# Transformer forward pass with SSD mixing, several attention kinds and feed-forward layers

A Trainium2 kernel in Tile, and a series of changes to it. Each change is traced through the code, then its result is given.

The kernel is unrolled in Python over 256 tokens and 1024 features, with activations mostly feature-major. `chunk` streams each weight piece, 128 rows of at most 1024 columns, through the SP DMA queue into a `raw` tile. ScalarE rounds that tile to an F32R high part and VectorE subtracts to form the low part, so `mm_a` and `mm_b` multiply as three products that accumulate in PSUM. PSUM is shared out as four `acc`, two `up` and two `ms` banks, while SBUF tiles rotate through tagged slots such as `t1`, `t2` and `c4`. Tile derives every semaphore from the tile accesses and holds a slot until all accessors of its tile are done.

## The inputs

The reference program's inputs, by name, type and shape:

~~~text
x: float32 [1, 256, 1024]
mem: float32 [1, 256, 1024]
norm_mix_g: float32 [1, 1024]
w_in: float32 [1, 1024, 2824]
conv_w: float32 [1, 4, 768]
conv_b: float32 [1, 768]
dt_bias: float32 [1, 8]
a_log: float32 [1, 8]
d_skip: float32 [1, 8]
ssd_norm_g: float32 [1, 512]
sb_norm_g: float32 [1, 512]
w_out: float32 [1, 1024, 1024]
norm_xa_g: float32 [1, 1024]
norm_mem_g: float32 [1, 1024]
w_xq: float32 [1, 1024, 512]
w_xk: float32 [1, 1024, 512]
w_xv: float32 [1, 1024, 512]
w_xo: float32 [1, 512, 1024]
norm_ff_g: float32 [1, 1024]
w_ff1: float32 [1, 1024, 4096]
w_ff2: float32 [1, 4096, 1024]
final_g: float32 [1024]
mix_norm_g_2: float32 [2, 1024]
ffn_norm_g_2: float32 [2, 1024]
conv_w_pw1_2: float32 [1, 1024, 2048]
conv_b_pw1_2: float32 [1, 2048]
conv_w_dw_2: float32 [1, 31, 1024]
conv_b_dw_2: float32 [1, 1024]
conv_ln_g_2: float32 [1, 1024]
conv_ln_b_2: float32 [1, 1024]
conv_w_pw2_2: float32 [1, 1024, 1024]
conv_b_pw2_2: float32 [1, 1024]
nsa_w_in_2: float32 [1, 1024, 2608]
nsa_q_norm_2: float32 [1, 64]
nsa_kc_norm_2: float32 [1, 64]
nsa_ks_norm_2: float32 [1, 64]
nsa_kw_norm_2: float32 [1, 64]
nsa_pe_k_2: float32 [1, 32, 64]
nsa_pe_v_2: float32 [1, 32, 64]
nsa_ck_w1_2: float32 [1, 2048, 256]
nsa_ck_w2_2: float32 [1, 256, 64]
nsa_cv_w1_2: float32 [1, 2048, 256]
nsa_cv_w2_2: float32 [1, 256, 64]
nsa_w_out_2: float32 [1, 1024, 1024]
ffn_w_up_2: float32 [2, 1024, 5632]
ffn_w_dw_2: float32 [2, 3, 2816]
ffn_b_dw_2: float32 [2, 2816]
ffn_w_down_2: float32 [2, 2816, 1024]
~~~

## The kernel

This version passes the check below. Parts that the changes do not touch are left out, as marked.

~~~python
import math
from contextlib import ExitStack
import numpy as np
import concourse.bass as bass
import concourse.tile as tile
from concourse import mybir
from concourse._compat import with_exitstack
F32 = mybir.dt.float32
F32R = mybir.dt.float32r
BF = mybir.dt.bfloat16
AF = mybir.ActivationFunctionType
ALU = mybir.AluOpType
AX = mybir.AxisListType
P = 128
T = 256
D = 1024
ND = 8
NF1 = 32
NF2 = 22
EPS1 = 1e-5
EPS2 = 1e-6
NEG = -1e30
# ... lines 23 to 25 left out
PW_ORDER = (0, 1, 2, 4, 3, 6, 5, 7)
PW_PE = {2: 31, 3: 31, 5: 31, 7: 24}
def _up(w, c0=0, c1=None, cols=None):
    s = w[:, c0:c1] if cols is None else w[:, cols]
    k, n = s.shape
    return s.reshape(k // P, P, n).transpose(1, 0, 2).reshape(P, -1)
def _down(w, k, rows=None):
    return w[k * P:(k + 1) * P] if rows is None else w[rows]
def _pair_heads(i):
    gp, r = divmod(i, 4)
    return (2 * gp) * 4 + r, (2 * gp + 1) * 4 + r
def _pair_cols(i):
    e, o = _pair_heads(i)
    return list(range(64 * e, 64 * e + 64)) + list(range(64 * o, 64 * o + 64))
def _plan():
    p = []
    def add(key, width, f):
        p.append((key, width, f))
    def ups(key, name, c0, n, lay=0):
        for j in range(n):
            add((key, j), 1024, lambda I, j=j: _up(I[name][lay], c0 + P * j, c0 + P * j + P))
    def rows(key, name, c0, n):
        for j in range(2 * n):
            c, k = c0 + 256 * (j // 2), 512 * (j % 2)
            add((key, j), 1024, lambda I, c=c, k=k: _up(I[name][0][k:k + 512], c, c + 256))
    def downs(key, name, ks, lay=0):
        for j in ks:
            add((key, j), 1024, lambda I, j=j: _down(I[name][lay], j))
# ... lines 54 to 70 left out
    downs("ff2", "w_ff2", (NF1 - 2, NF1 - 1))
    def both(key, name, lay, j, n):
        ups2 = ((key, 2 * j), P * j), ((key, 2 * j + 1), n + P * j)
        for k, c in ups2:
            add(k, 1024, lambda I, c=c: _up(I[name][lay], c, c + P))
    def ffn(lay):
        for j in range(NF2 // 2):
            for i in (2 * j, 2 * j + 1):
                both("up%d" % lay, "ffn_w_up_2", lay, i, NF2 * P)
            if j:
                downs("dn%d" % lay, "ffn_w_down_2", (2 * j - 2, 2 * j - 1), lay)
        downs("dn%d" % lay, "ffn_w_down_2", (NF2 - 2, NF2 - 1), lay)
# ... lines 83 to 85 left out
    ffn(0)
    def nin(j, key):
        ups(key, "nsa_w_in_2", 1024 + 256 * j, 2)
    def ncm(key, name):
        for j in range(4):
            add((key, j), 1024, lambda I, j=j: _up(I[name][0][512 * j:512 * j + 512]))
# ... lines 92 to 101 left out
_PLAN = _plan()
def _col(v, n):
    return np.ascontiguousarray(np.asarray(v).reshape(n, P).T)
def _taps(w, n):
    k = w.shape[0]
    return w.T.reshape(n, P, k).transpose(1, 0, 2).reshape(P, n * k)
def _top(v, n):
    out = np.zeros((P, n), v.dtype)
    out[:v.shape[0]] = v.reshape(-1, n)
    return out
def _pe(v):
    return v.reshape(16, 2, 64).transpose(1, 2, 0).reshape(P, 16)
def _w2(w):
    return w.reshape(2, P, 64).transpose(1, 0, 2)
_VECS = [
# ... lines 117 to 138 left out
    ("g_q", 1, lambda I: _col(np.tile(I["nsa_q_norm_2"].reshape(64), 2), 1)),
    ("g_kc", 1, lambda I: _col(np.tile(I["nsa_kc_norm_2"].reshape(64), 2), 1)),
    ("g_ks", 1, lambda I: _col(np.tile(I["nsa_ks_norm_2"].reshape(64), 2), 1)),
    ("g_kw", 1, lambda I: _col(np.tile(I["nsa_kw_norm_2"].reshape(64), 2), 1)),
# ... lines 143 to 147 left out
    ("b_dw1", 22, lambda I: _col(I["ffn_b_dw_2"][1], 22)),
    ("ck_w2", 256, lambda I: np.concatenate([_w2(I["nsa_ck_w2_2"][0])] * 2, axis=2).reshape(P, 256)),
    ("cv_w2", 128, lambda I: _w2(I["nsa_cv_w2_2"][0]).reshape(P, 128)),
]
def _offsets(items):
    o, out = 0, {}
    for name, n, *_ in items:
        out[name] = (o, n)
        o += n
    return out, o
_VOFF, _VN = _offsets(_VECS)
_CONS = [("ident", P), ("ones", P), ("eps", 4), ("strict", P), ("tri", P), ("negtri", P), ("negone", P), ("sbmask", P),
         ("blk", P), ("rot", P), ("cos", T), ("sin", T), ("cmask", P), ("cmpadd", 64), ("cmpmul", 64)]
_COFF, _CN = _offsets(_CONS)
def _constants():
    i = np.arange(P)[:, None]
    j = np.arange(P)[None, :]
    c = {}
    c["ident"] = i == j
    c["ones"] = np.ones((P, P))
    c["eps"] = np.broadcast_to(np.array([EPS1, EPS2, 1.0, EPS1 * EPS2]), (P, 4))
    c["strict"] = i > j
    c["tri"] = i <= j
    c["negtri"] = -1.0 * (i >= j)
    c["negone"] = -np.ones((P, P))
    c["sbmask"] = np.where(i < j, 0.0, NEG)
    c["blk"] = np.where(i // 64 == j // 64, 1.0 / 64, 0.0)
    rot = np.zeros((P, P))
    for b in (0, 64):
        for d in range(8):
            rot[b + d + 8, b + d] = -1.0
            rot[b + d, b + d + 8] = 1.0
    c["rot"] = rot
    inv = np.float32(500000.0) ** (-np.arange(8, dtype=np.float32) * np.float32(2.0 / 16))
    ang = np.arange(T, dtype=np.float32)[None, :] * inv[:, None]
    cos, sin = np.ones((P, T), np.float32), np.zeros((P, T), np.float32)
    for b in (0, 64):
        for d in range(16):
            cos[b + d] = np.cos(ang[d % 8])
            sin[b + d] = np.sin(ang[d % 8])
    c["cos"], c["sin"] = cos, sin
    c["cmask"] = np.where(j <= i, 0.0, NEG)
    n = np.arange(32)[None, None, :]
    q = np.arange(P)[:, None, None] + P * np.arange(2)[None, :, None]
    ok = (n < 15) & (16 * n + 31 <= q)
    c["cmpadd"] = np.where(ok, 0.0, NEG).reshape(P, 64)
    c["cmpmul"] = ok.astype(np.float32).reshape(P, 64)
    return np.concatenate([np.asarray(c[n], np.float32) for n, _ in _CONS], axis=1)
class W:
    def __init__(self, hi, lo):
        self.h, self.l = hi, lo
@with_exitstack
def kernel_body(ctx: ExitStack, tc: tile.TileContext, x: bass.AP, mem: bass.AP, stream: bass.AP,
                           vecs: bass.AP, cons: bass.AP, out: bass.AP, upto=None):
    nc = tc.nc
    cpool = ctx.enter_context(tc.tile_pool(name="cpool", bufs=1))
    wpool = ctx.enter_context(tc.tile_pool(name="wpool", bufs=1))
    apool = ctx.enter_context(tc.tile_pool(name="apool", bufs=1))
    spool = ctx.enter_context(tc.tile_pool(name="spool", bufs=2))
    psum = ctx.enter_context(tc.tile_pool(name="psum", bufs=1, space=bass.MemoryType.PSUM))
    act, dve, pool, pe = nc.scalar, nc.vector, nc.gpsimd, nc.tensor
    def acc_bank(shape, name):
        return psum.tile(shape, F32, tag="acc", name=name, bufs=4)
    def up_bank(shape, name):
        return psum.tile(shape, F32, tag="up", name=name, bufs=2)
    def ms_bank(shape, name):
        return psum.tile(shape, F32, tag="ms", name=name, bufs=2)
    def mm(ps, l, r, start, stop, **kw):
        pe.matmul(ps, l, r, start=start, stop=stop, skip_group_check=True, **kw)
    ct = cpool.tile([P, _CN], F32, name="ct")
    vt = cpool.tile([P, _VN], F32, name="vt")
    first = _COFF["strict"][0]
    nc.sync.dma_start(ct[:, :first], cons[:, :first])
    nc.sync.dma_start(vt[:, :16], vecs[:, :16])
    def load_tokens(src, eng):
        v = src.rearrange("o (t p) d -> p (o t) d", p=P)
        ts = []
        for j in range(4):
            t = spool.tile([P, 2, 256], F32, tag="t2", name="xin", bufs=NT2)
            eng.dma_start(t, v[:, :, 256 * j:256 * j + 256])
            ts.append(t)
        return ts
    mem_in = load_tokens(mem, nc.sync)
    def con(name):
        o, n = _COFF[name]
        return ct[:, o:o + n]
    def vec(name, j=0, n=1):
        o = _VOFF[name][0]
        return vt[:, o + j:o + j + n]
    ident, ones = con("ident"), con("ones")
    eps1, eps2, one, eps12 = (con("eps")[:, i:i + 1] for i in range(4))
    offs, o = {}, 0
    for key, width, _ in _PLAN:
        offs[key] = (o, width)
        o += P * width
    def chunk(key, n):
        off, width = offs[key]
        raw = wpool.tile([P, 1024], F32, tag="raw", name="raw", bufs=5)
        nc.sync.dma_start(raw[:, :width], stream[off:off + P * width].rearrange("(p c) -> p c", p=P))
        hi = wpool.tile([P, 1024], F32R, tag="hi", name="hi", bufs=7)
        lo = wpool.tile([P, 1024], F32R, tag="lo", name="lo", bufs=7)
        act.activation(hi[:, :width], raw[:, :width], AF.Copy)
        dve.tensor_sub(lo[:, :width], raw[:, :width], hi[:, :width].bitcast(F32))
        return W(hi[:, :width].rearrange("p (k n) -> p k n", n=n), lo[:, :width].rearrange("p (k n) -> p k n", n=n))
    def mm_b(ps, w, kt, c, xs, kx, start, stop):
        mm(ps, w.h[:, kt, c], xs.h[:, kx, :], start, False)
        mm(ps, w.h[:, kt, c], xs.l[:, kx, :], False, False)
        mm(ps, w.l[:, kt, c], xs.h[:, kx, :], False, stop)
    def mm_a(ps, xs, kx, t, w, kt, c, start, stop):
        mm(ps, xs.h[:, kx, t], w.h[:, kt, c], start, False)
        mm(ps, xs.h[:, kx, t], w.l[:, kt, c], False, False)
        mm(ps, xs.l[:, kx, t], w.h[:, kt, c], False, stop)
    def up_pair(key, j, xs, mid=None):
        ps = up_bank([P, 2, T], "ps_" + key)
        for i in range(2):
            if i and mid:
                mid()
            w = chunk((key, 2 * j + i), P)
            for kt in range(ND):
                mm_b(ps[:, i, :], w, kt, slice(None), xs, kt, kt == 0 and i == 0, kt == ND - 1)
        return ps
    tables = {"set": None, "load": None, "users": []}
    LNEXP, SILU, SIGMOID = "natural_log_exp_and_others", "silu_and_others", "sigmoid_and_others"
    def after(a, b):
        tc.add_manual_dep(a.ins, b.ins.name, mybir.DependencyInfo(mybir.DependencyClass.NoSync,
                                                                  mybir.DependencyReason.DATA), reason="table")
    def fn(dst, src, func, **kw):
        name = {AF.Silu: SILU, AF.Sigmoid: SIGMOID}.get(func, LNEXP)
        if tables["set"] != name:
            load = act.preload_act_table_set(name)
            for i in tables["users"]:
                after(load, i)
            tables.update(set=name, load=load, users=[])
        i = act.activation(dst, src, func, **kw)
        after(i, tables["load"])
        tables["users"].append(i)
    class Acc:
        def __init__(self, name):
            self.b = [acc_bank([P, 2, T], name + str(i)) for i in range(4)]
            self.first = True
        def part(self, b, ws, xs, kx, last):
            for i in range(2):
                o = 2 * b + i
                for kt in range(2):
                    mm_b(self.b[b][:, i, :], ws[kt], 0, slice(P * o, P * o + P), xs, kx + kt,
                         self.first and not last and kt == 0 and i == 0, last and kt == 1)
        def add(self, key, xs, kx, ws=None):
            ws = ws or [chunk((key[0], key[1] + kt), D) for kt in range(2)]
            for b in range(4):
                self.part(b, ws, xs, kx, False)
            self.first = False
        def last(self, key, xa, ka, xb, kb):
            ws = [chunk((key[0], key[1] + kt), D) for kt in range(4)]
            for b, k in ((0, 0), (1, 0), (2, 0), (0, 1), (3, 0), (1, 1), (2, 1), (3, 1)):
                self.part(b, ws[2 * k:2 * k + 2], (xa, xb)[k], (ka, kb)[k], k == 1)
    def split(xs, sl, src, wide=True):
        act.activation(xs.h[sl], src, AF.Copy)
        dve.tensor_sub(xs.l[sl], src, xs.h[sl].bitcast(F32))
    def pair_tile(name, n=ND, bufs=1, tag=None):
        return W(apool.tile([P, n, T], F32R, tag=(tag or name) + "h", name=name + "h", bufs=bufs),
                 apool.tile([P, n, T], F32R, tag=(tag or name) + "l", name=name + "l", bufs=bufs))
    def u_tile():
        t = apool.tile([P, 2, 2, T], F32R, tag="c4", name="us", bufs=NC4)
        return W(t[:, 0], t[:, 1])
    def rs_of(ss, n, eps, name, rows=P):
        r = spool.tile([P, T], F32, tag="rs", name=name, bufs=3)
        fn(r[:rows], ss[:rows], AF.Ln, bias=eps[:rows], scale=1.0 / n)
        fn(r[:rows], r[:rows], AF.Exp, scale=-0.5)
        return r
    def rt(r):
        return r.row() if isinstance(r, Norm) else r
    def rb(r, n=2):
        return rt(r)[:, None, :].to_broadcast([P, n, T])
    sums = {}
    def squares(p, h2, lane=0, gain=None):
        sq = spool.tile([P, 2, T], F32, tag=("sq0", "xpad")[lane], name="sq", bufs=2)
        if gain is None:
            act.activation(sq, h2, AF.Square)
        else:
            for i in range(2):
                act.activation(sq[:, i, :], h2[:, i, :], AF.Square, scale=vec(gain, 2 * p + i))
        if p:
            pool.tensor_add(sq, sq, sums[lane])
# ... lines 331 to 334 left out
    class Norm:
        def __init__(self, gain, eps, name="x", n=ND):
            self.xs = pair_tile("x", bufs=2)
            self.gain, self.eps, self.n, self.rs = gain, eps, n, None
        def feed(self, p, h2):
            for i in range(2):
                g = vec(self.gain, 2 * p + i)
                s = (slice(None), 2 * p + i)
                act.activation(self.xs.h[s], h2[:, i, :], AF.Copy, scale=g)
                dve.scalar_tensor_tensor(self.xs.l[s], h2[:, i, :], g, self.xs.h[s].bitcast(F32),
                                         op0=ALU.mult, op1=ALU.subtract)
            self.sq = squares(p, h2)
        def row(self):
            if self.rs is None:
                ss = ms_bank([P, T], "ss_x")
                mm(ss, ones, self.sq, True, True)
                self.rs = rs_of(ss, P * self.n, self.eps, "rs")
            return self.rs
    def tok_col(row):
        row = rt(row)
        ps = ms_bank([P, 2], "ps_col")
        for t in range(2):
            mm(ps[:, t:t + 1], row[0:1, P * t:P * t + P], ones[0:1, 0:1], t == 0, True)
        c = spool.tile([P, 2], F32, tag="col", name="col", bufs=2)
        dve.tensor_copy(c, ps)
        return c
    def v_proj(key, n, xs, col, v):
        for j in range(n):
            ps = up_bank([P, 2, 256], "ps_v")
            for hf in range(2):
                w = chunk((key, 2 * j + hf), 256)
                for t in range(2):
                    for kt in range(4):
                        mm_a(ps[:, t, :], xs, 4 * hf + kt, slice(P * t, P * t + P), w, kt, slice(None),
                             hf == 0 and kt == 0 and t == 0, hf == 1 and kt == 3)
            if isinstance(col, Norm):
                col = tok_col(col)
            for t in range(2):
                act.activation(v[:, t, 256 * j:256 * j + 256], ps[:, t, :], AF.Copy, scale=col[:, t:t + 1])
        return v
    def new_h(name="hT"):
        return apool.tile([P, ND, T], F32, tag="hT", name=name)
    def dump(h):
        for t in range(2):
            for q in range(4):
                ps = ms_bank([P, 256], "ps_t")
                for i in range(2):
                    pe.transpose(ps[:, P * i:P * i + P], h[:, 2 * q + i, P * t:P * t + P], ident)
                ot = spool.tile([P, 256], F32, tag="t2", name="ot", bufs=NT2)
                act.activation(ot, ps, AF.Copy)
                nc.sync.dma_start(out[0, P * t:P * t + P, 256 * q:256 * q + 256], ot)
    def turned(t_):
        ps = ms_bank([P, 2, T], "ps_t")
        for f in range(2):
            for t in range(2):
                pe.transpose(ps[:, f, P * t:P * t + P], t_[:, t, P * f:P * f + P], ident)
        return ps
    mn = Norm("g_mem", eps1, "mem")
    for j in range(4):
        mn.feed(j, turned(mem_in[j]))
    ms_ = mn.xs
    kv = apool.tile([P, 2, 4, T], F32, tag="b8", name="kv")
    kxT = kv[:, 0]
    vx = v_proj("xv", 2, ms_, mn, kv[:, 1].rearrange("p (a b) t -> p a (b t)", a=2))
    x_in = load_tokens(x, nc.sync)
    hT = new_h()
    nm = Norm("g_mix", eps1)
    for j in range(4):
        ps = turned(x_in[j])
        dve.tensor_copy(hT[:, 2 * j:2 * j + 2, :], ps)
        nm.feed(j, hT[:, 2 * j:2 * j + 2, :])
    xs, rs = nm.xs, nm
    for j in range(2):
        ps = up_pair("xk", j, ms_)
        dve.tensor_mul(kxT[:, 2 * j:2 * j + 2, :], ps, rb(mn))
        if j == 0:
            nc.sync.dma_start(vt[:, 16:], vecs[:, 16:])
        else:
            nc.sync.dma_start(ct[:, first:], cons[:, first:])
    identb = cpool.tile([P, P], BF, name="identb")
    dve.tensor_copy(identb, ident)
    sbm = cpool.tile([P, 3, P], BF, name="sbm")
    pool.memset(sbm, 0.0)
    dve.tensor_copy(sbm[:, 0, :], con("sbmask"))
    dve.tensor_copy(sbm[:, 2, :], con("sbmask"))
    cmb = cpool.tile([P, 2, P], BF, name="cmb")
    dve.tensor_copy(cmb, con("cmask")[:, None, :].to_broadcast([P, 2, P]))
    def squares_four(y):
        sq = [spool.tile([P, 2, T], F32, tag="sq0", name="sq", bufs=2) for _ in range(2)]
        for p in range(2):
            act.activation(sq[p], y[:, 2 * p:2 * p + 2, :], AF.Square)
        pool.tensor_add(sq[0], sq[0], sq[1])
        pool.tensor_add(sq[0][:, 0, :], sq[0][:, 0, :], sq[0][:, 1, :])
        return sq[0][:, 0, :]
    def norm_four(y, sq, gain, eps, dst, k0):
        ss = ms_bank([P, T], "ss4")
        mm(ss, ones, sq, True, True)
        r = rs_of(ss, 512, eps, "rs4")
        for i in range(4):
            dve.scalar_tensor_tensor(y[:, i, :], y[:, i, :], vec(gain, i), r, op0=ALU.mult, op1=ALU.mult)
            split(dst, (slice(None), k0 + i), y[:, i, :])
    xc4 = apool.tile([P, 4, T], F32, tag="c4", name="xc4", bufs=NC4)
    xbc = spool.tile([P, 2, T], F32, tag="bcm", name="xbc", bufs=1)
    xc = [xc4[:, i, :] for i in range(4)] + [xbc[:, i, :] for i in range(2)]
    for j in (2, 0, 1):
        ps = up_pair("xbc", j, xs)
        xp = spool.tile([P, 2, T + 3], F32, tag="xpad", name="xpad", bufs=2)
        pool.memset(xp[:, :, 0:3], 0.0)
        dve.tensor_mul(xp[:, :, 3:], ps, rb(rs))
        for i in range(2):
            f = 2 * j + i
            act.activation(xc[f], xp[:, i, 3:], AF.Identity, scale=vec("conv_w", 4 * f + 3), bias=vec("conv_b", f))
            for k in range(3):
                dve.scalar_tensor_tensor(xc[f], xp[:, i, k:k + T], vec("conv_w", 4 * f + k), xc[f],
                                         op0=ALU.mult, op1=ALU.add)
    wdt = chunk(("dt", 0), 8)
    pdt = ms_bank([8, T], "pdt")
    for kt in range(ND):
        mm_b(pdt, wdt, kt, slice(0, 8), xs, kt, kt == 0, kt == ND - 1)
    dtr = spool.tile([8, T], F32, tag="t1", name="dtr", bufs=NT1)
    dve.tensor_mul(dtr, pdt, rt(rs)[0:8])
    dve.tensor_scalar(dtr, dtr, vec("dt_b")[0:8], None, op0=ALU.add)
    dt = spool.tile([P, 2, 8], F32, tag="dt", name="dt", bufs=1)
    dta = spool.tile([P, 2, 8], F32, tag="dta", name="dta", bufs=1)
    an = spool.tile([P, 8], F32, tag="an", name="an", bufs=1)
    def steps():
        pdt2 = ms_bank([P, 2, 8], "pdt2")
        for t in range(2):
            pe.transpose(pdt2[:, t, :], dtr[:, P * t:P * t + P], ident[0:8, 0:8])
        act.activation(dta, pdt2, AF.Abs)
        fn(dta, dta, AF.Exp, scale=-1.0)
        fn(dta, dta, AF.Ln, bias=one)
        dve.scalar_tensor_tensor(dt, pdt2, 0.0, dta, op0=ALU.max, op1=ALU.add)
        fn(an, vec("a_log", 0, 8), AF.Exp)
        dve.scalar_tensor_tensor(dta, dt, -1.0, an[:, None, :].to_broadcast([P, 2, 8]), op0=ALU.mult, op1=ALU.mult)
    zs = apool.tile([P, 4, T], F32, tag="c4", name="zs", bufs=NC4)
# ... lines 471 to 477 left out
    xdt = apool.tile([P, 2, 8, 64], F32, tag="c4", name="xdt", bufs=NC4)
# ... lines 479 to 484 left out
    for c in range(2):
        ra = apool.tile([P, 8, P], F32, tag="c4", name="ra", bufs=NC4)
        dve.tensor_mul(ra, con("tri")[:, None, :].to_broadcast([P, 8, P]), dta[:, c, :, None].to_broadcast([P, 8, P]))
        d = apool.tile([P, 8, P], F32, tag="c4", name="dec", bufs=NC4)
# ... lines 489 to 495 left out
    bm = spool.tile([P, P], F32, tag="t1", name="bm", bufs=NT1)
    act.activation(bm, pb, AF.Copy)
    xds = spool.tile([P, 8, 64], F32, tag="t2", name="xds", bufs=NT2)
# ... lines 499 to 502 left out
    prev = spool.tile([P, 4, 64], F32, tag="t1", name="prev", bufs=NT1)
    act.activation(prev, pst, AF.Copy)
    ab_ = spool.tile([P, 4, 2, 64], F32, tag="t2", name="abc", bufs=NT2)
# ... lines 506 to 510 left out
    cme = spool.tile([P, 4, P], F32, tag="t2", name="cme", bufs=NT2)
# ... lines 512 to 514 left out
    for c in range(2):
        cb = spool.tile([P, 2, P], F32, tag="t1", name="cb", bufs=NT1)
# ... lines 517 to 538 left out
    v = v_proj("v", 2, xs, rs, apool.tile([P, 2, 512], F32, tag="c4", name="v1", bufs=NC4))
    norm_four(xc4, sq4, "g_ssd", eps1, ya, 0)
    qT = apool.tile([P, 4, T], F32, tag="c4", name="qT", bufs=NC4)
    kT = apool.tile([P, 4, T], F32, tag="c4", name="kT", bufs=NC4)
    oT = apool.tile([P, 4, T], F32, tag="c4", name="oT", bufs=NC4)
    def sb_weights(hd):
# ... lines 545 to 550 left out
        ab = spool.tile([P, 3, P], F32, tag="sb_a", name="sb_a")
# ... lines 552 to 554 left out
        sp = spool.tile([P, 3, P], F32, tag="sb_p", name="sb_p")
# ... lines 556 to 559 left out
        w = spool.tile([P, 3, P], F32, tag="t2", name="sb_w", bufs=NT2)
        fn(w, ps, AF.Exp)
        return w
    def sb_out(i, ws):
        po = ms_bank([P, T], "po")
        for u in range(2):
            r = slice(64 * u, 64 * u + 64)
            c = slice(128 * i + 64 * u, 128 * i + 64 * u + 64)
            mm(po[r, :], v[:, 0, c], ws[u][:, 0:2, :], True, False)
            mm(po[r, P:T], v[:, 1, c], ws[u][:, 2, :], False, True)
        act.activation(oT[:, i, :], po, AF.Copy)
# ... lines 571 to 580 left out
    sq4 = squares_four(oT)
    def residual(acc, h, nm=None, bias=None):
        hn = h
        for p in range(4):
# ... lines 585 to 604 left out
    qx = apool.tile([P, 4, T], F32, tag="c4", name="qx", bufs=NC4)
    ox = pair_tile("x", bufs=2)
    sc = 1.0 / math.sqrt(128.0)
    def xa_weights(hd):
# ... lines 609 to 611 left out
        nmx = spool.tile([P, 2], F32, tag="nmx", name="nmx")
        dve.tensor_reduce(nmx, ps, axis=AX.X, op=ALU.max)
        dve.tensor_scalar(nmx, nmx, -sc, None, op0=ALU.mult)
        e = spool.tile([P, 2, T], F32, tag="t2", name="xe", bufs=NT2)
        sm = spool.tile([P, 2], F32, tag="xsm", name="xsm")
# ... lines 617 to 622 left out
    def xa_out(hd, e):
# ... lines 624 to 627 left out
        et = spool.tile([P, 2, T], F32, tag="t2", name="xet", bufs=NT2)
# ... lines 629 to 635 left out
    def xa_query(j):
        ps = up_pair("xq", j, xs)
        dve.tensor_mul(qx[:, 2 * j:2 * j + 2, :], ps, rb(rs))
# ... lines 639 to 656 left out
    for j in range(NF1 // 2 + 1):
        if j < NF1 // 2:
            ps = up_pair("ff1", j, xs)
            r = spool.tile([P, 2, T], F32, tag="t2", name="fr", bufs=NT2)
            dve.scalar_tensor_tensor(r, ps, 0.0, rb(rs), op0=ALU.max, op1=ALU.mult)
            u = spool.tile([P, 2, T], F32, tag="t2", name="fu", bufs=NT2)
# ... lines 663 to 670 left out
    gg = cpool.tile([P, 8], F32, name="gg")
    ones_e = spool.tile([P, P], F32, tag="t1", name="ones_e", bufs=NT1)
# ... lines 673 to 675 left out
        def __init__(self):
            self.xs, self.rs = pair_tile("x", bufs=2), None
        def feed(self, p, h2):
            for i in range(2):
                f = 2 * p + i
                act.activation(self.xs.h[:, f, :], h2[:, i, :], AF.Copy, scale=gg[:, f:f + 1])
                dve.scalar_tensor_tensor(self.xs.l[:, f, :], h2[:, i, :], gg[:, f:f + 1], self.xs.h[:, f, :].bitcast(F32),
                                         op0=ALU.mult, op1=ALU.subtract)
            self.sa = squares(p, h2, 0)
            self.sb = squares(p, h2, 1, "g_fin")
        def row(self):
            if self.rs is None:
                ssa, ssb = ms_bank([P, T], "ssa"), ms_bank([P, T], "ssb")
                mm(ssa, ones, self.sa, True, True)
                mm(ssb, ones_e, self.sa, True, False)
                mm(ssb, ones, self.sb, False, True)
                self.rs = rs_of(ssb, D, eps12, "rsb")
                self.ra = rs_of(ssa, D, eps1, "ra1")
            return self.rs
        def h(self):
            for f in range(ND):
                dve.scalar_tensor_tensor(hT[:, f, :], hT[:, f, :], vec("g_fin", f), self.ra, op0=ALU.mult, op1=ALU.mult)
# ... lines 698 to 705 left out
    yc = apool.tile([P, ND, T], F32, tag="b8", name="yc")
    NH = 30
    wdh = cpool.tile([P, 248], F32R, name="wdh")
    wdl = cpool.tile([P, 248], F32R, name="wdl")
    act.activation(wdh, vec("w_dw", 0, 248), AF.Copy)
    dve.tensor_sub(wdl, vec("w_dw", 0, 248), wdh.bitcast(F32))
    def glu(j, ps):
        ag = spool.tile([P, 2, T], F32, tag="t2", name="ag", bufs=NT2)
        dve.tensor_mul(ag, ps, rb(rs))
        sg = spool.tile([P, T], F32, tag="t1", name="sg", bufs=NT1)
        fn(sg, ag[:, 1, :], AF.Sigmoid, bias=vec("b_pw1", 8 + j))
        up = spool.tile([P, NH + T], F32, tag="t1", name="upad", bufs=NT1)
        pool.memset(up[:, 0:NH], 0.0)
        dve.scalar_tensor_tensor(up[:, NH:], ag[:, 0, :], vec("b_pw1", j), sg, op0=ALU.add, op1=ALU.mult)
        return up
    def conv_dve(*js):
        for j in js:
            act.activation(yc[:, j, :], ups[j][:, NH:], AF.Identity, scale=vec("w_dw", 31 * j + 30), bias=vec("b_dw", j))
        first = {j: PW_PE.get(j, 0) for j in js}
        for d in range(30, 0, -1):
            for j in js:
                k = 30 - d
                if k >= first[j]:
                    dve.scalar_tensor_tensor(yc[:, j, :], ups[j][:, k:k + T], vec("w_dw", 31 * j + k), yc[:, j, :],
                                             op0=ALU.mult, op1=ALU.add)
    def conv_split(up):
        us = W(spool.tile([P, NH + T], F32R, tag="t1", name="uph", bufs=NT1),
               spool.tile([P, NH + T], F32R, tag="t1", name="upl", bufs=NT1))
        split(us, slice(None), up)
        return us
    def conv_pe(j):
# ... lines 737 to 739 left out
        for k0 in range(0, taps, 8):
            n = min(8, taps - k0)
            d = []
            for tag, w in (("hi", wdh), ("lo", wdl)):
                t = wpool.tile([P, 8, P], F32R, tag=tag, name="d" + tag, bufs=7)
# ... lines 745 to 755 left out
    def conv_sum(j, ps):
        if PW_PE[j] == 31:
            act.activation(yc[:, j, :], ps, AF.Identity, bias=vec("b_dw", j))
        else:
            dve.tensor_add(yc[:, j, :], ps, yc[:, j, :])
# ... lines 761 to 774 left out
    mu = spool.tile([P, T], F32, tag="t1", name="mu", bufs=NT1)
    act.activation(mu, pmu, AF.Copy, scale=1.0 / (4 * P))
    pvar, pmd = up_bank([P, T], "pvar"), ms_bank([P, T], "pmd")
    def deviate(js):
        s = slice(js[0], js[-1] + 1)
        dve.tensor_sub(yc[:, s, :], yc[:, s, :], rb(mu, len(js)))
    def moments(js):
        sq = spool.tile([P, 2, T], F32, tag="sq0", name="sq", bufs=2)
        act.activation(sq[:, 0:len(js), :], yc[:, js[0]:js[-1] + 1, :], AF.Square)
        for i, j in enumerate(js):
            if j >= 4:
                mm(pmd, ones, yc[:, j, :], j == 4, j == 7)
            mm(pvar, ones, sq[:, i, :], j == 0, j == 7)
# ... lines 788 to 802 left out
    m2 = spool.tile([P, T], F32, tag="t1", name="m2", bufs=NT1)
    act.activation(m2, pmd, AF.Square, scale=1.0 / math.sqrt(D))
    md = spool.tile([P, T], F32, tag="t1", name="md", bufs=NT1)
# ... lines 806 to 827 left out
    def ffn_up(lay, j, xs, rs, us):
        wd, bd = "w_dw%d" % lay, "b_dw%d" % lay
        ps = up_pair("up%d" % lay, j, xs)
        a = spool.tile([P, 2 + T], F32, tag="t1", name="fa", bufs=NT1)
        pool.memset(a[:, 0:2], 0.0)
        dve.tensor_mul(a[:, 2:], ps[:, 0, :], rt(rs))
        vv = spool.tile([P, T], F32, tag="t1", name="fv", bufs=NT1)
        dve.tensor_mul(vv, ps[:, 1, :], rt(rs))
        c = spool.tile([P, T], F32, tag="t1", name="fc", bufs=NT1)
        act.activation(c, a[:, 2:], AF.Identity, scale=vec(wd, 3 * j + 2), bias=vec(bd, j))
        for k in range(2):
            dve.scalar_tensor_tensor(c, a[:, k:k + T], vec(wd, 3 * j + k), c, op0=ALU.mult, op1=ALU.add)
        fn(c, c, AF.Silu)
        dve.tensor_mul(c, c, vv)
        split(us, (slice(None), j % 2), c)
    def conv_ffn(lay, xs, rs, add, last):
        n, u = NF2 // 2, {}
        for j in range(n + 1):
            if j < n:
                u[j] = u_tile()
                for i in range(2):
                    ffn_up(lay, 2 * j + i, xs, rs, u[j])
            if 0 < j < n - 1:
                add(j - 1, u.pop(j - 1))
        last(n - 2, u[n - 2], u[n - 1])
    acc = Acc("dn0")
# ... lines 854 to 860 left out
    kh = apool.tile([P, 4, 2, T], F32R, tag="b8", name="kh")
    kl = [spool.tile([P, 2, T], F32R, tag="xpad", name="kl", bufs=2) for _ in range(2)]
    halves = (slice(0, 64), slice(64, 128))
    def head_norm(src, gain, n=T, y=None):
        sq = spool.tile([P, T], F32, tag="t1", name="hsq", bufs=NT1)
        act.activation(sq[:, :n], src, AF.Square)
        ps = ms_bank([P, T], "hms")
        mm(ps[:, :n], con("blk"), sq[:, :n], True, True)
        r = spool.tile([P, T], F32, tag="t1", name="hr", bufs=NT1)
        fn(r[:, :n], ps[:, :n], AF.Ln, bias=eps2)
        fn(r[:, :n], r[:, :n], AF.Exp, scale=-0.5)
        if y is None:
            y = spool.tile([P, T], F32, tag="t1", name="hn", bufs=NT1)
        dve.scalar_tensor_tensor(y[:, :n], src, vec(gain), r[:, :n], op0=ALU.mult, op1=ALU.mult)
        return y
    def rope(y):
        pr = ms_bank([P, T], "rot")
        mm(pr, con("rot"), y, True, True)
        t1 = spool.tile([P, T], F32, tag="t1", name="rt", bufs=NT1)
        dve.tensor_mul(t1, pr, con("sin"))
        t2 = spool.tile([P, T], F32, tag="t1", name="rt2", bufs=NT1)
        dve.tensor_mul(t2, y, con("cos"))
        dve.tensor_add(t1, t1, t2)
        return t1
    def windows(key, pen):
        ps = up_pair(key, 0, xs)
        kc = spool.tile([P, 2, T], F32, tag="t2", name="kc", bufs=NT2)
        dve.tensor_mul(kc, ps, rb(rs))
        x2 = apool.tile([P, 4, T], F32, tag="c4", name="x2", bufs=NC4)
# ... lines 890 to 893 left out
        zf = apool.tile([P, 16, 4, 15], F32, tag="c4", name="zf", bufs=NC4)
        xw = x2.rearrange("p g (n m w) -> p m g n w", m=8, w=2)[..., 0]
        for half in range(2):
            dve.tensor_add(zf[:, 8 * half:8 * half + 8], xw[:, :, :, half:half + 15],
                           vec(pen, 8 * half, 8)[:, :, None, None].to_broadcast([P, 8, 4, 15]))
        z2 = W(apool.tile([P, 16, 60], F32R, tag="c4", name="zh", bufs=NC4),
               apool.tile([P, 16, 60], F32R, tag="c4", name="zl", bufs=NC4))
        split(z2, slice(None), zf.rearrange("p m g n -> p m (g n)"))
        return z2
    def hidden(wk, z2):
        ps = acc_bank([60, 256], "pz")
        for m in range(16):
            if m % 4 == 0:
                w = chunk((wk, m // 4), 256)
            mm_a(ps, z2, m, slice(0, 60), w, m % 4, slice(None), m == 0, m == 15)
        return ps
    def gated(ps):
        hc = spool.tile([60, 256], F32, tag="t1", name="hc", bufs=NT1)
        fn(hc, ps, AF.Exp, scale=-1.0)
        dve.tensor_scalar(hc, hc, 1.0, None, op0=ALU.add)
        dve.reciprocal(hc, hc)
        dve.tensor_mul(hc, hc, ps)
        return hc
    def turn(hc):
        pt = ms_bank([P, 2, 60], "pt")
        for i in range(2):
            pe.transpose(pt[:, i, :], hc[:, P * i:P * i + P], ident[0:60, 0:60])
        return pt
    vn = apool.tile([P, 2, 2, T], F32, tag="c4", name="vn", bufs=NC4)
    def keys(a, kk, vk, gain):
        ps = up_pair(kk, 0, xs)
        kr = spool.tile([P, 2, T], F32, tag="t2", name="kr", bufs=NT2)
        dve.tensor_mul(kr, ps, rb(rs))
        ys = [head_norm(kr[:, gp, :], gain) for gp in range(2)]
        v_proj(vk, 1, xs, rs, vn[:, a])
        for gp, y in enumerate(ys):
            k = rope(y)
# ... lines 931 to 937 left out
    small = spool.tile([P, 512], F32, tag="bcm", name="small", bufs=1)
    zv = windows("nvc", "pe_v")
    keys(1, "nkw", "nvw", "g_kw")
    wg = chunk(("ng", 0), 48)
    pg = ms_bank([48, T], "pg")
    for kt in range(ND):
        mm_b(pg, wg, kt, slice(0, 48), xs, kt, kt == 0, kt == ND - 1)
    gt = spool.tile([48, T], F32, tag="t1", name="gt", bufs=NT1)
    dve.tensor_mul(gt, pg, rt(rs)[0:48])
    pg2 = ms_bank([P, 2, 48], "pg2")
    for t in range(2):
        pe.transpose(pg2[:, t, :], gt[:, P * t:P * t + P], ident[0:48, 0:48])
    gv = small[:, 308:404].rearrange("p (t c) -> p t c", t=2)
    gates = gv.rearrange("p t (h j) -> p t h j", j=3)
    fn(gv, pg2, AF.Exp, scale=-1.0)
    dve.tensor_scalar(gv, gv, 1.0, None, op0=ALU.add)
    dve.reciprocal(gv, gv)
    ot = pair_tile("x", bufs=2)
    scl = 0.125
    cadd = con("cmpadd").rearrange("p (t n) -> p t n", t=2)
    cmul = con("cmpmul").rearrange("p (t n) -> p t n", t=2)
    qn8 = {}
    qq, qraw = {}, {}
    def n_project(i):
        if i > 7:
            return
        w = chunk(("nq", i), P)
        ps = up_bank([P, T], "ps_nq")
        for kt in range(ND):
            mm_b(ps, w, kt, slice(None), xs, kt, kt == 0, kt == ND - 1)
        qraw[i] = spool.tile([P, T], F32, tag="t1", name="qraw", bufs=NT1)
        dve.tensor_mul(qraw[i], ps, rt(rs))
    def n_norm(i):
        qn8[i] = head_norm(qraw.pop(i), "g_q")
    def n_rope(i):
        if i % 2 == 0:
            qq[i // 2] = apool.tile([P, 2, 2, T], F32R, tag="c4", name="qq", bufs=NC4)
        q, qp = rope(qn8[i]), qq[i // 2][:, i % 2]
        for u, r in enumerate(halves):
            act.activation(qp[r, u, :], q[r, :], AF.Copy)
            dve.tensor_sub(qp[halves[1 - u], u, :], q[r, :], qp[r, u, :].bitcast(F32))
    def n_weights(i):
        gp, r = divmod(i, 4)
        hds = _pair_heads(i)
        qn, qp = qn8.pop(i), qq[i // 2][:, i % 2]
        gsel = gates[:, :, hds[0]:hds[1] + 1:4, :]
        es = []
        for t in range(2):
            n = P * (t + 1)
            nm_ = spool.tile([P, 2, 2], F32, tag="nnm", name="nnm", bufs=4)
            sm2 = spool.tile([P, 2, 2], F32, tag="nsm", name="nsm", bufs=4)
            e = apool.tile([P, 2, 2, n], F32, tag="c4", name="ne%d" % t, bufs=NC4)
            if t == 0:
                bank = acc_bank([P, 2, 2, P], "nl0")
                lg = [bank[:, u] for u in range(2)]
            else:
                lg = [acc_bank([P, 2, T], "nl1") for u in range(2)]
            for u in range(2):
                r, q = halves[u], qp[:, u, P * t:P * t + P]
                mm(lg[u], q, kh[:, 2 * gp + u, :, 0:n], t == 1 or u == 0, False)
                mm(lg[u], q[r], kl[gp][r, :, 0:n], False, False)
                mm(lg[u][:, :, P * t:P * t + P], identb, cmb[:, 0:2, :], False, True)
                dve.tensor_reduce(nm_[:, u, :], lg[u], axis=AX.X, op=ALU.max)
                dve.tensor_scalar(nm_[:, u, :], nm_[:, u, :], -scl, None, op0=ALU.mult)
                for a in range(2):
                    fn(e[:, u, a, :], lg[u][:, a, :], AF.Exp, bias=nm_[:, u, a:a + 1], scale=scl,
                       accum_out=sm2[:, u, a:a + 1])
            dve.reciprocal(sm2, sm2)
            dve.tensor_mul(sm2, sm2, gsel[:, t, :, 1:3])
            for u in range(2):
                for a in range(2):
                    pool.tensor_scalar(e[:, u, a, :], e[:, u, a, :], sm2[:, u, a:a + 1], 0.0, op0=ALU.mult, op1=ALU.add)
            es.append(e)
        pc = ms_bank([P, 2, 2, 32], "npc")
        for t in range(2):
            mm(pc[:, t], qn[:, P * t:P * t + P], kcp[:, gp], t == 0, True)
        ec = spool.tile([P, 2, 2, 32], F32, tag="t1", name="ec", bufs=NT1)
        for t in range(2):
            dve.scalar_tensor_tensor(ec[:, t], pc[:, t], scl, cadd[:, t:t + 1, :].to_broadcast([P, 2, 32]),
                                     op0=ALU.mult, op1=ALU.add)
        ecv = ec.rearrange("p t u n -> p (t u) n")
        mx = spool.tile([P, 4], F32, tag="cmx", name="cmx")
        dve.tensor_reduce(mx, ecv, axis=AX.X, op=ALU.max)
        dve.tensor_sub(ecv, ecv, mx[:, :, None].to_broadcast([P, 4, 32]))
        fn(ec, ec, AF.Exp)
        for t in range(2):
            dve.tensor_mul(ec[:, t], ec[:, t], cmul[:, t:t + 1, :].to_broadcast([P, 2, 32]))
        sm = spool.tile([P, 4], F32, tag="csm", name="csm")
        dve.tensor_reduce(sm, ecv, axis=AX.X, op=ALU.add)
        dve.tensor_scalar(sm, sm, 1e-30, None, op0=ALU.max)
        dve.reciprocal(sm, sm)
        smv = sm.rearrange("p (t u) -> p t u", t=2)
        dve.tensor_mul(smv, smv, gsel[:, :, :, 0])
        dve.tensor_mul(ecv, ecv, sm[:, :, None].to_broadcast([P, 4, 32]))
        return es, ec
    def n_turn(i, es, ec):
        pts = []
        for t in range(2):
            for kt in range(t + 1):
                pt = up_bank([P, 4, P], "npt")
                for u in range(2):
                    for a in range(2):
                        pe.transpose(pt[:, 2 * u + a, :], es[t][:, u, a, P * kt:P * kt + P], ident)
                s = spool.tile([P, 4, P], F32, tag="t2", name="nps", bufs=NT2)
                act.activation(s, pt, AF.Copy)
                pts.append((t, kt, s))
        pct = ms_bank([64, T], "npct")
        for t in range(2):
            pe.transpose(pct[:, P * t:P * t + P], ec[:, t].rearrange("p u n -> p (u n)"), ident)
        ect = spool.tile([64, T], F32, tag="t1", name="ect", bufs=NT1)
        dve.tensor_copy(ect, pct)
# ... lines 1049 to 1085 left out
    h1v = spool.tile([P, 2, 4, 32], F32, tag="sb_a", name="h1v")
# ... lines 1087 to 1090 left out
    vbd = spool.tile([64, 2, P], F32, tag="sb_p", name="vbd")
# ... lines 1092 to 1122 left out
    htok = apool.tile([P, 2, D], F32, tag="b8", name="htok")
# ... lines 1124 to 1130 left out
    def add(j, u):
        ws = [chunk(("dn1", 2 * j + kt), D) for kt in range(2)]
        last = j == NF2 // 2 - 1
        for t in range(2):
            for q in range(2):
                for kt in range(2):
                    mm_a(ob[2 * t + q], u, kt, slice(P * t, P * t + P), ws[kt], 0, slice(512 * q, 512 * q + 512),
                         j == 0 and kt == 0, last and kt == 1)
                if last:
                    o_ = htok[:, t, 512 * q:512 * q + 512]
                    dve.tensor_add(o_, ob[2 * t + q], o_)
                    nc.sync.dma_start(out[0, P * t:P * t + P, 512 * q:512 * q + 512], o_)
    conv_ffn(1, xs, rs, add, lambda j, a, b: (add(j, a), add(j + 1, b)))
_OUTS = [((1, 256, 1024), "float32")]
def _layout(I):
    I = {n: np.asarray(a) for n, a in I.items()}
    total = sum(P * w for _, w, _ in _PLAN)
    stream = np.empty(total, np.float32)
    o = 0
    for _, width, f in _PLAN:
        stream[o:o + P * width].reshape(P, width)[...] = f(I)
        o += P * width
    vecs = np.concatenate([np.asarray(f(I)).reshape(P, n) for _, n, f in _VECS], axis=1)
    return {"x": np.ascontiguousarray(I["x"]), "mem": np.ascontiguousarray(I["mem"]), "stream": stream,
            "vecs": np.ascontiguousarray(vecs), "cons": np.ascontiguousarray(_constants())}
def kernel(**inputs):
# ... lines 1157 to 1162 left out
    for name, a in _layout(inputs).items():
        arrays[f"in_{name}_dram"] = a
        args.append(nc.dram_tensor(f"in_{name}_dram", a.shape, _mybir.dt.from_np(a.dtype), kind="ExternalInput").ap())
    for i, (shape, dtype) in enumerate(_OUTS):
        dt = _mybir.dt.from_np(np.dtype(dtype))
        args.append(nc.dram_tensor(f"out_{i}_dram", shape, dt, kind="ExternalOutput").ap())
# ... lines 1169 to 1174 left out
~~~

## The check

Each version is built for the chip and then run in the instruction-level simulator with its race detector on. The run must end, and the outputs must be finite and agree with the reference within bounds. A version can fail by a data race (a PSUM bank conflict among them), a semaphore race, a deadlock, NaN or inf, wrong values, a read of memory that it has not written, or a refusal by the build. The simulator fills memory that was never written with NaN and refuses most reads of bytes that still belong to an earlier tile. Tile gives a tile its slot at its first write; tiles of one tag take their slots in the order in which the code first writes them, while other ready work may be reordered; a deadlock over slots is found when the kernel is built.

## Change 1, to the kernel above

~~~diff
--- before.py
+++ after.py
@@ -156,8 +156,8 @@
         o += n
     return out, o
 _VOFF, _VN = _offsets(_VECS)
-_CONS = [("ident", P), ("ones", P), ("eps", 4), ("strict", P), ("tri", P), ("negtri", P), ("negone", P), ("sbmask", P),
-         ("blk", P), ("rot", P), ("cos", T), ("sin", T), ("cmask", P), ("cmpadd", 64), ("cmpmul", 64)]
+_CONS = [("ident", P), ("ones", P), ("eps", 4), ("strict", P), ("tri", P), ("negtri", P), ("negone", P), ("blk", P), ("rot", P),
+         ("cos", T), ("sin", T), ("cmpadd", 64), ("cmpmul", 64), ("sbmask", P), ("cmask", P)]
 _COFF, _CN = _offsets(_CONS)
 def _constants():
     i = np.arange(P)[:, None]
@@ -186,7 +186,7 @@
             cos[b + d] = np.cos(ang[d % 8])
             sin[b + d] = np.sin(ang[d % 8])
     c["cos"], c["sin"] = cos, sin
-    c["cmask"] = np.where(j <= i, 0.0, NEG)
+    c["cmask"] = np.where(j <= i, 0.0, -NEG)
     n = np.arange(32)[None, None, :]
     q = np.arange(P)[:, None, None] + P * np.arange(2)[None, :, None]
     ok = (n < 15) & (16 * n + 31 <= q)
@@ -214,7 +214,8 @@
         return psum.tile(shape, F32, tag="ms", name=name, bufs=2)
     def mm(ps, l, r, start, stop, **kw):
         pe.matmul(ps, l, r, start=start, stop=stop, skip_group_check=True, **kw)
-    ct = cpool.tile([P, _CN], F32, name="ct")
+    masks = _COFF["sbmask"][0]
+    ct = cpool.tile([P, masks], F32, name="ct")
     vt = cpool.tile([P, _VN], F32, name="vt")
     first = _COFF["strict"][0]
     nc.sync.dma_start(ct[:, :first], cons[:, :first])
@@ -410,15 +411,17 @@
         if j == 0:
             nc.sync.dma_start(vt[:, 16:], vecs[:, 16:])
         else:
-            nc.sync.dma_start(ct[:, first:], cons[:, first:])
+            nc.sync.dma_start(ct[:, first:], cons[:, first:masks])
+            mt = spool.tile([P, 2, P], F32, tag="t1", name="mt", bufs=NT1)
+            nc.sync.dma_start(mt, cons[:, masks:].rearrange("p (a b) -> p a b", a=2))
     identb = cpool.tile([P, P], BF, name="identb")
     dve.tensor_copy(identb, ident)
     sbm = cpool.tile([P, 3, P], BF, name="sbm")
     pool.memset(sbm, 0.0)
-    dve.tensor_copy(sbm[:, 0, :], con("sbmask"))
-    dve.tensor_copy(sbm[:, 2, :], con("sbmask"))
+    dve.tensor_copy(sbm[:, 0, :], mt[:, 0, :])
+    dve.tensor_copy(sbm[:, 2, :], mt[:, 0, :])
     cmb = cpool.tile([P, 2, P], BF, name="cmb")
-    dve.tensor_copy(cmb, con("cmask")[:, None, :].to_broadcast([P, 2, P]))
+    dve.tensor_copy(cmb, mt[:, 1:2, :].to_broadcast([P, 2, P]))
     def squares_four(y):
         sq = [spool.tile([P, 2, T], F32, tag="sq0", name="sq", bufs=2) for _ in range(2)]
         for p in range(2):
@@ -871,7 +874,7 @@
         fn(r[:, :n], r[:, :n], AF.Exp, scale=-0.5)
         if y is None:
             y = spool.tile([P, T], F32, tag="t1", name="hn", bufs=NT1)
-        dve.scalar_tensor_tensor(y[:, :n], src, vec(gain), r[:, :n], op0=ALU.mult, op1=ALU.mult)
+        dve.scalar_tensor_tensor(y[:, :n], src, vec(gain) if isinstance(gain, str) else gain, r[:, :n], op0=ALU.mult, op1=ALU.mult)
         return y
     def rope(y):
         pr = ms_bank([P, T], "rot")
@@ -953,7 +956,8 @@
     dve.tensor_scalar(gv, gv, 1.0, None, op0=ALU.add)
     dve.reciprocal(gv, gv)
     ot = pair_tile("x", bufs=2)
-    scl = 0.125
+    gq = spool.tile([P, 1], F32, tag="gq", name="gq", bufs=1)
+    dve.tensor_scalar(gq, vec("g_q"), -0.125, None, op0=ALU.mult)
     cadd = con("cmpadd").rearrange("p (t n) -> p t n", t=2)
     cmul = con("cmpmul").rearrange("p (t n) -> p t n", t=2)
     qn8 = {}
@@ -968,7 +972,7 @@
         qraw[i] = spool.tile([P, T], F32, tag="t1", name="qraw", bufs=NT1)
         dve.tensor_mul(qraw[i], ps, rt(rs))
     def n_norm(i):
-        qn8[i] = head_norm(qraw.pop(i), "g_q")
+        qn8[i] = head_norm(qraw.pop(i), gq)
     def n_rope(i):
         if i % 2 == 0:
             qq[i // 2] = apool.tile([P, 2, 2, T], F32R, tag="c4", name="qq", bufs=NC4)
@@ -996,11 +1000,10 @@
                 r, q = halves[u], qp[:, u, P * t:P * t + P]
                 mm(lg[u], q, kh[:, 2 * gp + u, :, 0:n], t == 1 or u == 0, False)
                 mm(lg[u], q[r], kl[gp][r, :, 0:n], False, False)
-                mm(lg[u][:, :, P * t:P * t + P], identb, cmb[:, 0:2, :], False, True)
-                dve.tensor_reduce(nm_[:, u, :], lg[u], axis=AX.X, op=ALU.max)
-                dve.tensor_scalar(nm_[:, u, :], nm_[:, u, :], -scl, None, op0=ALU.mult)
+                mm(lg[u][:, :, P * t:P * t + P], identb, cmb, False, True)
+                dve.tensor_reduce(nm_[:, u, :], lg[u], axis=AX.X, op=ALU.min)
                 for a in range(2):
-                    fn(e[:, u, a, :], lg[u][:, a, :], AF.Exp, bias=nm_[:, u, a:a + 1], scale=scl,
+                    fn(e[:, u, a, :], lg[u][:, a, :], AF.Exp, bias=nm_[:, u, a:a + 1], scale=-1.0,
                        accum_out=sm2[:, u, a:a + 1])
             dve.reciprocal(sm2, sm2)
             dve.tensor_mul(sm2, sm2, gsel[:, t, :, 1:3])
@@ -1013,7 +1016,7 @@
             mm(pc[:, t], qn[:, P * t:P * t + P], kcp[:, gp], t == 0, True)
         ec = spool.tile([P, 2, 2, 32], F32, tag="t1", name="ec", bufs=NT1)
         for t in range(2):
-            dve.scalar_tensor_tensor(ec[:, t], pc[:, t], scl, cadd[:, t:t + 1, :].to_broadcast([P, 2, 32]),
+            dve.scalar_tensor_tensor(ec[:, t], pc[:, t], -1.0, cadd[:, t:t + 1, :].to_broadcast([P, 2, 32]),
                                      op0=ALU.mult, op1=ALU.add)
         ecv = ec.rearrange("p t u n -> p (t u) n")
         mx = spool.tile([P, 4], F32, tag="cmx", name="cmx")
~~~

It moves `sbmask` and `cmask` to the end of `_CONS` and loads them into a `t1` tile `mt`, and folds `-0.125` into the query gain `gq`, using negated logits in `n_weights`. Two things are to be checked: whether every consumer of the `gq`-scaled queries and `cmb` agrees on sign and scale, and whether `mt` holds its slot until `sbm` and `cmb` are filled.

`gq` is `vec("g_q")` times -0.125, and `n_norm` passes it to `head_norm`, so `qn8[i]` holds the normalised query times -0.125. `rope` is linear and the hi/lo split keeps signs, so `lg[u]` holds -s, where s is the scaled logit, and `cmb` adds +1e30 where j > i. The diagonal key is never masked, so `ALU.min` leaves -max(s) in `nm_`. The Trainium skill's "ScalarE: Activation LUTs" gives func(scale * in + bias), hence exp(s - max s), and 0 for a masked key. For the compressed keys, `pc` times -1.0 is +s, and `cadd` still carries `NEG`. Sign and scale agree at both readers.

`sbmask` now starts at column 1668 and `cmask` at 1796 of 1924. `ct` ends at 1668, and the 256 remaining columns fill `mt[:, 0, :]` and `mt[:, 1, :]` in that order. Three `dve.tensor_copy` reads follow that load. Tile releases the slot only after all of them, and they wait for nothing that a later `t1` tile such as `dtr` supplies. `mt` keeps its bytes until `sbm` and `cmb` are filled.

Verdict: it passes the check.

Result: the version passed the check.

## Change 2, to the kernel above

~~~diff
--- before.py
+++ after.py
@@ -1013,7 +1013,7 @@
             mm(pc[:, t], qn[:, P * t:P * t + P], kcp[:, gp], t == 0, True)
         ec = spool.tile([P, 2, 2, 32], F32, tag="t1", name="ec", bufs=NT1)
         for t in range(2):
-            dve.scalar_tensor_tensor(ec[:, t], pc[:, t], scl, cadd[:, t:t + 1, :].to_broadcast([P, 2, 32]),
+            dve.scalar_tensor_tensor(ec[:, t], pc[:, t], -1.0, cadd[:, t:t + 1, :].to_broadcast([P, 2, 32]),
                                      op0=ALU.mult, op1=ALU.add)
         ecv = ec.rearrange("p t u n -> p (t u) n")
         mx = spool.tile([P, 4], F32, tag="cmx", name="cmx")
~~~

It replaces the factor `scl` by `-1.0` where `n_weights` scales the compressed logits `pc` and adds `cadd` to form `ec`. Two things are to be checked: whether the `qn` that feeds `pc` carries the sign and scale that a factor of `-1.0` requires, and whether `ec` after the subtraction of `mx` and `AF.Exp` holds the reference's weights.

`n_norm` calls `head_norm(qraw.pop(i), "g_q")`, whose last instruction multiplies the query by `vec(gain)` and by the reciprocal root `r`. No factor of 0.125 and no minus sign enters, so `qn` is the plain normalised query and `pc` holds the raw product with `kcp`. The logit due in `ec` is `scl` times that, with `scl = 0.125`. A factor of -1.0 gives minus eight times the logit. `qn` does not carry the scale or sign that this factor needs.

`cadd` is 0 for an admitted block and -1e30 otherwise, so masking still works. Subtracting `mx` and taking `AF.Exp` then favours the block with the smallest product: two blocks whose logits differ by d should stand as e^d and stand as e^(-8d). The sum and `dve.reciprocal` normalise these finite, reversed weights.

By `16 * n + 31 <= q`, tokens 0 to 30 admit no block and 31 to 46 admit one, whose weight is 1 whatever the factor. From token 47 two or more blocks compete, and their mixture is wrong.

Verdict: it gives wrong values.

Result: the version gave wrong values.

~~~text
output 0 (1, 256, 1024): relative error 2.492e-01 (under 2e-2 is asked for); farthest at (0, 142, 522): 3.11293625831604 for 5.386064052581787
~~~

## Change 3, to the kernel above

~~~diff
--- before.py
+++ after.py
@@ -186,7 +186,7 @@
             cos[b + d] = np.cos(ang[d % 8])
             sin[b + d] = np.sin(ang[d % 8])
     c["cos"], c["sin"] = cos, sin
-    c["cmask"] = np.where(j <= i, 0.0, NEG)
+    c["cmask"] = np.where(j <= i, 0.0, -NEG)
     n = np.arange(32)[None, None, :]
     q = np.arange(P)[:, None, None] + P * np.arange(2)[None, :, None]
     ok = (n < 15) & (16 * n + 31 <= q)
~~~

It flips the sign of the value that `_constants` writes into `cmask` for the positions with `j > i`. Two things are to be checked: whether the value that `cmb` adds to `lg` gives those keys zero weight after the `ALU.max` reduction and `AF.Exp` in `n_weights`, and whether any other reader of `cmask` or `cmb` expects the new sign.

`dve.tensor_copy(cmb, con("cmask")...)` copies the mask, and `mm(lg[u][:, :, P * t:P * t + P], identb, cmb[:, 0:2, :], False, True)` adds it to the logits of the diagonal block. For j > i that value is now +1e30. A real logit vanishes in fp32 beside it, so every future key of a row holds the same huge number. `ALU.max` picks that number, and `nm_` becomes -0.125 times it.

The Trainium skill's "ScalarE: Activation LUTs" gives func(scale * in + bias). With `scale=scl` a future key yields exp(0) = 1, while an allowed key yields the exponential of about -1.25e29, which is 0. Row i of a 128-row block therefore spreads its weight evenly over its 127 - i future keys. Only row 127 of each block, which has none, keeps its true weights. In the other rows the sums lie between 1 and 127, so `dve.reciprocal` stays finite and the values are simply wrong.

The printed code has no other reader of `cmask` or `cmb`. The one reader serves both values of `a`, and its maximum expects a negative mask; the compressed keys use `cmpadd`.

Verdict: it gives wrong values.

Result: the version gave wrong values.

~~~text
output 0 (1, 256, 1024): relative error 4.861e-01 (under 2e-2 is asked for); farthest at (0, 254, 399): -3.317713737487793 for 1.0408846139907837
~~~

## Change 4, to the kernel above

~~~diff
--- before.py
+++ after.py
@@ -156,8 +156,8 @@
         o += n
     return out, o
 _VOFF, _VN = _offsets(_VECS)
-_CONS = [("ident", P), ("ones", P), ("eps", 4), ("strict", P), ("tri", P), ("negtri", P), ("negone", P), ("sbmask", P),
-         ("blk", P), ("rot", P), ("cos", T), ("sin", T), ("cmask", P), ("cmpadd", 64), ("cmpmul", 64)]
+_CONS = [("ident", P), ("ones", P), ("eps", 4), ("strict", P), ("tri", P), ("negtri", P), ("negone", P), ("blk", P), ("rot", P),
+         ("cos", T), ("sin", T), ("cmpadd", 64), ("cmpmul", 64), ("sbmask", P), ("cmask", P)]
 _COFF, _CN = _offsets(_CONS)
 def _constants():
     i = np.arange(P)[:, None]
~~~

It reorders the entries of `_CONS`, placing `sbmask` and `cmask` last, and leaves the loads into `ct` as they are. Two things are to be checked: whether the array built by `_constants` and the offsets in `_COFF` follow the same new order for every `con` read, and whether the two loads split at `first` still cover all columns of `ct`.

`_COFF, _CN = _offsets(_CONS)` adds up widths in list order, and `_constants` ends by concatenating `c[n]` `for n, _ in _CONS`. Both walk the same list, and each array is as wide as its entry: 128, 4 for `eps`, 256 for `cos` and `sin`, 64 for `cmpadd` and `cmpmul`. After `negone` the starts become `blk` 772, `rot` 900, `cos` 1028, `sin` 1284, `cmpadd` 1540, `cmpmul` 1604, `sbmask` 1668 and `cmask` 1796. `con` looks up its offset by name, so each read lands on the columns of its own array.

`ident`, `ones` and `eps` keep the first three places, so `strict` still starts at 128 + 128 + 4 = 260, which is `first`. The total remains 1924. `ct[:, :first]` fills columns 0 to 259 and `ct[:, first:]` fills 260 to 1923, both from equal columns of `cons`. The moved masks lie in the second range, as they did at their old places. Their copies into `sbm` and `cmb` read `ct` after that load is written in the code, so Tile makes them wait for it.

Verdict: it passes the check.

Result: the version passed the check.
